# A change to a kernel

A Trainium2 kernel in raw Bass. Each change is traced through the code before it is run; then its result is given, and at the end why.

## The inputs

From the reference program:

~~~python
D_MODEL = 1024
BATCH = 1
SEQ = 256
DEPTH = 2
N_HEADS = 16
HEAD_DIM = D_MODEL // N_HEADS
D_FF = 4 * D_MODEL
N_A_LAYERS = DEPTH // 2
N_B_LAYERS = DEPTH - N_A_LAYERS
MOBA_BLOCK = 256
MOBA_TOPK = 3
MOBA_Q_CHUNK = 16
FOX_Q_BLOCK = 128
RMS_EPS = 1e-6
NEG_INF = -1e30
DEPTH_2 = 1
EXPAND = 2
D_MIX = EXPAND * D_MODEL
D_SSD = D_MIX // 2
D_MLA = D_MIX - D_SSD
SSD_HEAD_DIM = 64
SSD_HEADS = D_SSD // SSD_HEAD_DIM
SSD_GROUPS = 2
SSD_HPG = SSD_HEADS // SSD_GROUPS
SSD_STATE = 128
CONV_WIDTH = 4
CHUNK = 128
MLA_HEADS = 8
QK_NOPE = 64
QK_ROPE = 32
QK_DIM = QK_NOPE + QK_ROPE
V_HEAD = D_MLA // MLA_HEADS
Q_LORA = 384
KV_LORA = 256
ROPE_THETA = 10000.0
Q_BLOCK = 128
D_FF_2 = 2816
N_MOD = 9
EPS = 1e-6
D_CONV = D_SSD + 2 * SSD_GROUPS * SSD_STATE
IN_WIDTHS = (D_SSD, D_SSD, SSD_GROUPS * SSD_STATE, SSD_GROUPS * SSD_STATE,
             SSD_HEADS, Q_LORA, KV_LORA, QK_ROPE)
D_IN_PROJ = sum(IN_WIDTHS)
IN_SPLITS = tuple(int(v) for v in np.cumsum(IN_WIDTHS)[:-1])
def setup_inputs(seed=0):
    out = dict(first_inputs(seed))
    for name, value in second_inputs(seed + 1).items():
        if name != "x":
            out[name + "_2"] = value
    return out
def setup_inputs(seed=0):
    import zlib
    import numpy as np
    out = dict(_drawn_inputs(seed))
    spreads = {}
    factors = {'attn_norm': 8.0,
     'kv_norm': 8.0,
     'mlp_norm': 3.275,
     'final_norm': 2.708,
     'conv_b_2': 7.442,
     'd_skip_2': 7.442,
     'ssd_norm_w_2': 3.302,
     'q_norm_w_2': 8.0,
     'kv_norm_w_2': 3.142,
     'mla_norm_w_2': 3.257,
     'norm_ffn2_2': 3.438}
    for name, (base, spread) in spreads.items():
        noise = np.random.default_rng([zlib.crc32(name.encode()), seed]).standard_normal(out[name].shape)
        drawn = base * np.exp(spread * noise) if base else spread * noise
        out[name] = __import__('jax').numpy.asarray(drawn.astype(out[name].dtype))
    for name, factor in factors.items():
        out[name] = (out[name] * factor).astype(out[name].dtype)
    return out
~~~

## The kernel

This version passes the check below. Parts that the changes do not touch are left out, as marked.

~~~python
import itertools
from contextlib import ExitStack
import numpy as np
import concourse.bass as bass
from concourse import mybir
ALU = mybir.AluOpType
ACT = mybir.ActivationFunctionType
AX_X = mybir.AxisListType.X
F32 = mybir.dt.float32
F32R = mybir.dt.float32r
I32 = mybir.dt.int32
U32 = mybir.dt.uint32
P = 128
S = 256
TT = S // P
D = 1024
CT = D // P
# ... lines 18 to 21 left out
HM = 8
# ... lines 23 to 25 left out
VH = 128
# ... lines 27 to 29 left out
NEG = -1e30
EPS = 1e-6
SEG = S + P
# ... lines 33 to 91 left out
def build(nc, t_in, out):
    g = t_in
    with ExitStack() as ctx:
        def sb(name, shape, dt=F32):
            return ctx.enter_context(nc.sbuf_tensor(name, shape, dt))
        def sem(name):
            return ctx.enter_context(nc.semaphore(name))
# ... lines 99 to 107 left out
        hl = sb("hl", [P, MLP_BODY, 2, S], F32R)
        work = sb("work", [P, 6 * SEG])
        stage = sb("stage", [P, 11264])
# ... lines 111 to 119 stand in the diff
        wf = sb("wf", [P, CT, H])
        wfh = sb("wfh", [P, CT, H], F32R)
        wfl = sb("wfl", [P, CT, H], F32R)
        hb = sb("hb", [P, 4, H])
        modT = sb("modT", [P, 3, 24])
# ... lines 125 to 127 left out
        newt = sb("newt", [P, 5, 4])
# ... lines 129 to 135 left out
        rowc = sb("rowc", [P, SEG], F32R)
        rowf = sb("rowf", [P, SEG])
        selr = sb("selr", [P, H], F32R)
# ... lines 139 to 142 left out
        ps = ctx.enter_context(nc.psum_tensor("ps", [P, 8, 512], F32))
        ah, al = a2[:, :, 0], a2[:, :, 1]
        wflat = work[:]
        hr = wflat[:, 0:512]
        hs = wflat[:, 512:1024]
        tb = wflat[:, 0:2 * SEG].rearrange("p (b n) -> p b n", b=2)
        pb = wflat[:, 2 * SEG:4 * SEG].rearrange("p (b n) -> p b n", b=2)
        pt = wflat[:, 4 * SEG:6 * SEG].rearrange("p (b n) -> p b n", b=2)
        pt4 = xn[:].rearrange("p t n -> p (t n)")[:, 0:4 * SEG].rearrange("p (b n) -> p b n", b=4)
        st = stage[:]
        qx = st[:, 0:4096].rearrange("p (h n) -> p h n", h=H)
        vt = st[:, 4096:6144].rearrange("p (t n) -> p t n", t=TT)
        kx = st[:, 6144:10240].rearrange("p (h n) -> p h n", h=H)
        aslot = st[:, 6144:6144 + ADA_RING * D].rearrange("p (b n) -> p b n", b=ADA_RING)
        aacc = st[:, 6144 + ADA_RING * D:6144 + (ADA_RING + 1) * D]
        rows = aacc.rearrange("p (j n) -> p j n", j=CT)
        z = st[:, 0:2048].rearrange("p (t n) -> p t n", t=TT)
        xsT = st[:, 2048:4096].rearrange("p (c n) -> p c n", c=CT)
        xdt = st[:, 2048:4096].rearrange("p (t n) -> p t n", t=TT)
        tail = st[:, 4096:4096 + TT * TAILW].rearrange("p (t n) -> p t n", t=TT)
        xs = st[:, 4096:6144].rearrange("p (t n) -> p t n", t=TT)
        vm = st[:, 6144:8192].rearrange("p (t n) -> p t n", t=TT)
        qtok = st[:, 8192:9728].rearrange("p (t n) -> p t n", t=TT)
        ktok = st[:, 9728:11264].rearrange("p (t n) -> p t n", t=TT)
# ... lines 167 to 181 stand in the diff
        def conv_buf(u):
            return wflat[:, 512 * (u % 2):512 * (u % 2) + 512].rearrange("p (q n) -> p q n", q=2)
        def conv_w(tap, c):
# ... lines 185 to 190 left out
        x_landed = [sem(f"x_landed{t}") for t in range(TT)]
        first_landed = sem("first_landed")
        first_hi = sem("first_hi")
# ... lines 194 to 200 stand in the diff
        nb_landed = sem("nb_landed")
        const = sem("const")
        rows_T = sem("rows_T")
# ... lines 204 to 237 left out
        r_ready = sem("r_ready")
# ... lines 239 to 262 left out
        a_sum = sem("a_sum")
        a_red = sem("a_red")
        place_done = sem("place_done")
# ... lines 266 to 272 stand in the diff
        sp_in = sem("sp_in")
        sp_exp = sem("sp_exp")
        sp_one = sem("sp_one")
# ... lines 276 to 316 left out
        row_ps = sem("row_ps")
        dec_exp = sem("dec_exp")
        dec_m = sem("dec_m")
# ... lines 320 to 343 left out
        def bank(b, n=512):
            return ps[:, b, 0:n]
# ... lines 346 to 357 left out
        def up_end(n0, i, j, per, body):
            first = n0 + (1 if per == 2 else 2)
            later = n0 + per * j + (0 if per == 2 else 1)
# ... lines 361 to 368 stand in the diff
            return dst[0:DH, 4 * quad + 1:4 * quad + 4:2]
        def unit_size(n):
            if U_TAIL <= n < U_TAIL + 4:
# ... lines 372 to 377 left out
        def load_rows(eng, tbl, names, row0):
            for name, k in names:
                v = g[name]
                src = {1: lambda: v.rearrange("(r n) -> r n", n=P),
# ... lines 382 to 384 left out
                eng.dma_start(rows[row0[name]:row0[name] + k, tbl, :], src).then_inc(landed_, 16)
        block = ctx.enter_context(nc.Block())
        @block.sync
        def _(sp):
            for t in range(TT):
                sp.dma_start(x[:, t], g["x"][0, t * P:(t + 1) * P, :]).then_inc(x_landed[t], 16)
            def load(n, s, src, land=None):
                kn, w = src.shape[1], src.shape[2]
                if not isinstance(n, int) or n >= RING:
                    sp.wait_ge(w_lo, n - RING + 1)
                sp.dma_start(w_view(raw, s, kn, w), src).then_inc(w_landed[s], 16)
# ... lines 396 to 481 left out
        def _(pool):
            G = nc.gpsimd
            n = [0]
            def link(ins):
                n[0] += 1
                ins.then_inc(pstep, 1)
# ... lines 488 to 507 stand in the diff
            link(G.iota(kx[one], pattern=[[0, H], [1, S]], base=0, channel_multiplier=0,
                        allow_small_or_imprecise_dtypes=True))
            for h in range(H):
                slope = float(np.float32(2.0 ** (-8.0 * (h + 1) / H)))
                G.tensor_scalar(kx[one, h], kx[one, h], slope * DH ** 0.5, None, ALU.mult).then_inc(krow_done, 1)
            pool.wait_ge(krow_done, H)
            link(G.memset(place[:], 0.0))
            link(G.tensor_copy(place[:, 96:128], ident[:, 0:32]))
            for q in range(1, 3):
                link(G.tensor_tensor(place[:, 96:128], place[:, 96:128], ident[:, 32 * q:32 * q + 32], ALU.add))
            G.tensor_tensor(place[:, 96:128], place[:, 96:128], ident[:, 96:128], ALU.add).then_inc(place_done, 1)
# ... lines 519 to 536 left out
        def _(act):
# ... lines 538 to 572 left out
            def gained(stage_name, dst, gain, shift=None, npairs=4, bank_of=TBANK, ntiles=CT, first=0):
                for j in range(first, npairs):
# ... lines 575 to 578 left out
                    for q in range(n):
                        c = 2 * j + q
                        n0 = P if stage_name == "mix" and j == 0 else 0
                        src = ps[:, bank_of[j], q * S + n0:(q + 1) * S]
# ... lines 583 to 592 left out
            def scale_rows(idx):
                act.wait_ge(r_ready, idx + 1)
                A.activation(xn[:, 1], x[:, 1], ACT.Copy, scale=newt[:, 2, 1:2]).then_inc(xn1_done, 1)
# ... lines 596 to 609 left out
            def root(b, t):
                act.wait_ge(m_part, 2 * b + t + 1)
                A.activation(newt[:, 1, t:t + 1], newt[:, 0, t:t + 1], ACT.Sqrt).then_inc(root_part, 1)
# ... lines 613 to 625 left out
            def part_norm(b, ahead=None):
                root_table()
                for t in range(TT):
# ... lines 629 to 638 left out
                    A.activation(xn[:, t, cols], (xn if b == 0 else x)[:, t, cols], ACT.Copy,
                                 scale=newt[:, 2, t:t + 1]).then_inc(xn_act, 1)
            def plain(h0, j, dst):
                act.wait_ge(pv_done, h0 + 4 * (j + 1))
                A.activation(dst, by_c(bank(4 + j % 2)), ACT.Copy).then_inc(in_hi, 1)
# ... lines 644 to 652 left out
            def p_copy(hg, h):
# ... lines 654 to 656 left out
                A.activation(pt[:, h % 2], bank(2 + h % 2, SEG), ACT.Copy).then_inc(p_copied, 1)
            def w_copy(hg, h):
# ... lines 659 to 661 left out
                A.activation(pt4[:, h % 4], bank(2 + h % 2, SEG), ACT.Copy).then_inc(p_copied, 1)
# ... lines 663 to 677 left out
            def conv_silu(u):
                act.wait_ge(conv_acc, u + 1)
                dst = xsT[:, 2 * u:2 * u + 2] if u < 4 else bc[:, 2 * (u - 4):2 * (u - 4) + 2]
                A.activation(dst, conv_buf(u), ACT.Silu).then_inc(conv_out, 1)
            def kv_copy(half):
                act.wait_ge(w_used, U_KV[half] + 1)
                src = banks(0, 768).rearrange("p (h n) -> p h n", h=4)
                A.activation(ktok[:, 0].rearrange("p (h n) -> p h n", h=HM)[:, 4 * half:4 * half + 4, 0:NOPE],
                             src[:, :, 0:NOPE], ACT.Copy)
                A.activation(vm[:, 0].rearrange("p (h n) -> p h n", h=HM)[:, 4 * half:4 * half + 4],
                             src[:, :, NOPE:192], ACT.Copy).then_inc(mq_tok, 1)
# ... lines 689 to 705 left out
            def tok_copy(idx, b0, dst):
                act.wait_ge(w_used, TOK_END[idx])
                act.wait_ge(r_ready, idx + 1)
                A.activation(dst, banks(b0, dst.shape[1]), ACT.Copy, scale=newt[:, 2, 0:1]).then_inc(tok_copied, 1)
            def chunk(cs, used_units, b, silu, buf):
# ... lines 711 to 715 left out
                if silu:
                    A.activation(hr, bank(b), ACT.Silu).then_inc(gated, 1)
                    act.wait_ge(h_sq, cs1)
                    A.activation(hh[:, buf].rearrange("p c n -> p (c n)"), hs, ACT.Copy).then_inc(h_hi, 1)
                else:
                    A.activation(hr, bank(b), ACT.Relu).then_inc(gated, 1)
# ... lines 722 to 793 left out
            act.wait_ge(ident_done, 1)
# ... lines 795 to 918 left out
            A.activation(rowc[0:H], rowf[0:H], ACT.Copy).then_inc(crow_hi, 1)
            act.wait_ge(r_ready, 3)
            A.activation(xn[:, 1], xn[:, 1], ACT.Copy, scale=newt[:, 2, 1:2]).then_inc(mla_act, 1)
            act.wait_ge(ac_done, 1)
            for h in range(H):
                act.wait_ge(row_ps, h + 1)
                if h >= 2:
                    act.wait_ge(dec_m, h - 1)
                b = h % 2
                A.activation(tb[:, b, 0:S], bank(b, S), ACT.Exp, bias=nac[:, 0, h:h + 1])
                A.activation(tb[:, b, S:SEG], ps[:, b, S:SEG], ACT.Exp, bias=nac[:, 1, h:h + 1]).then_inc(dec_exp, 1)
# ... lines 930 to 949 left out
            for t in range(TT):
# ... lines 951 to 954 left out
                A.activation(x[:, t, 0:512], hs if t == 0 else hr, ACT.Copy, scale=newt[:, 2, t:t + 1]).then_inc(out_act, 1)
# ... lines 956 to 958 left out
        def _(dve):
# ... lines 960 to 962 left out
            def link(ins):
                n[0] += 1
                ins.then_inc(dstep, 1)
                dve.wait_ge(dstep, n[0])
# ... lines 967 to 987 left out
            def rstd(cols, width, ready=None):
                m, guess, y, p = (newt[:, k, 0:cols] for k in range(4))
                link(V.tensor_scalar(m, sums[:, 0:cols], 1.0 / width, EPS, ALU.mult, ALU.add))
                link(V.tensor_scalar(guess.bitcast(U32), m.bitcast(U32), 1, None, ALU.logical_shift_right))
                link(V.tensor_scalar(y.bitcast(I32), guess.bitcast(I32), -1.0, float(0x5F3759DF), ALU.mult, ALU.add))
                for step in range(3):
                    link(V.scalar_tensor_tensor(p, y, -0.5, m, ALU.mult, ALU.mult))
                    link(V.tensor_tensor(p, p, y, ALU.mult))
                    ins = V.scalar_tensor_tensor(y, p, 1.5, y, ALU.add, ALU.mult)
                    if step < 2 or ready is None:
                        link(ins)
                if ready is not None:
                    norms[0] += 1
                    ins.then_inc(ready, 1)
                    dve.wait_ge(ready, norms[0])
# ... lines 1003 to 1012 stand in the diff
            def norm(j):
                dve.wait_ge(sq_done, 2 * j + 2)
                r = rstd(2, D, r_ready)
# ... lines 1016 to 1018 left out
            def gained(stage_name, hi, lo, gain, shift=None, npairs=4, bank_of=TBANK, ntiles=CT, first=0):
                for j in range(first, npairs):
# ... lines 1021 to 1029 left out
                    elif shift is None:
                        for q in range(min(2, ntiles - 2 * j)):
                            c = 2 * j + q
                            src = ps[:, bank_of[j], q * S:(q + 1) * S]
                            ins = V.scalar_tensor_tensor(lo[:, c], src, gain(c), hi[:, c].bitcast(F32),
# ... lines 1035 to 1040 left out
            def first_tile(hi, lo, c):
                src = tmp2[:, 0, c * S:(c + 1) * S]
                link(V.tensor_copy(hi[:, c], src))
                return V.tensor_tensor(lo[:, c], src, hi[:, c].bitcast(F32), ALU.subtract)
# ... lines 1045 to 1049 left out
            def plain(stage_name, j, hi, lo):
                dve.wait_ge(in_hi, PAIR0[stage_name] + j + 1)
                V.tensor_tensor(lo, by_c(bank(4 + j % 2)), hi.bitcast(F32), ALU.subtract).then_inc(in_ready, 1)
            def qk_copy(n0, m):
                dve.wait_ge(w_used, n0 + QK_POS[m] + 1)
                dst, quad = (qx if m % 2 else kx), m // 2
                for odd, heads_ in ((0, even_heads), (1, odd_heads)):
                    r = rB[DH * odd:DH * odd + DH].unsqueeze(1).to_broadcast([DH, 2, S])
                    ins = V.tensor_tensor(heads_(dst, quad), qk_half(m, odd), r, ALU.mult)
                ins.then_inc(qk_copied, 1)
            def tok_copy(idx, b0, dst):
                dve.wait_ge(w_used, TOK_END[idx])
                V.tensor_scalar(dst, banks(b0 + 2, dst.shape[1]), newt[:, 2, 1:2], None, ALU.mult).then_inc(tok_copied2, 1)
            def head_max(hg, h, src, scale):
                b = h % 2
                V.tensor_tensor_reduce(src[:, 0:P], src[:, 0:P], maskv[:, P:S], 1.0, LOWEST, ALU.add, ALU.max, mx[:, b, 0:1])
                link(V.tensor_tensor_reduce(src[:, P:SEG], src[:, P:SEG], maskv[:], 1.0, LOWEST, ALU.add, ALU.max,
# ... lines 1067 to 1070 left out
            def o_part(h0, lo, hi):
# ... lines 1072 to 1075 left out
                src = lambda t: ps[:, 7, t * VH:t * VH + VH] if hi == HM else ps[:, 6 - 2 * half + t, 0:n]
                for t in range(TT):
                    V.tensor_tensor(xn[:, t, lo * VH:hi * VH].rearrange("p (h n) -> p h n", n=VH),
                                    src(t).rearrange("p (h n) -> p h n", n=VH),
                                    rinv[:, t, lo:hi].unsqueeze(2).to_broadcast([P, hi - lo, VH]),
                                    ALU.mult).then_inc(o_ready, 1)
            def block_heads(n0, h0, att, stage_name):
                scale = DH ** -0.5
                def p_max(h):
                    dve.wait_ge(scored, h0 + h + 1)
                    head_max(h0 + h, h, bank(h % 2, SEG), scale)
                def normalise(h):
                    dve.wait_ge(exped, h0 + h + 1)
                    link(V.reciprocal(rinv[:, :, h:h + 1], rs[:, :, h:h + 1]))
                    w = pb[:, h % 2]
                    V.tensor_scalar(w[:, 0:P], w[:, 0:P], rinv[:, 0, h:h + 1], None, ALU.mult)
                    V.tensor_scalar(w[:, P:SEG], w[:, P:SEG], rinv[:, 1, h:h + 1], None,
# ... lines 1093 to 1115 left out
            def mla_heads(h0, scale):
                for h in range(HM):
                    dve.wait_ge(scored, h0 + h + 1)
                    head_max(h0 + h, h, bank(h % 2, SEG), scale)
# ... lines 1120 to 1127 stand in the diff
                dve.wait_ge(conv0, u + 1)
                for k in range(1, 4):
                    for q in range(2):
# ... lines 1131 to 1146 left out
            def residual(idx, t, v):
# ... lines 1148 to 1152 left out
                V.tensor_tensor(xv, xv, bank(WO_BANK[t][v]), ALU.add).then_inc(x_ready if v else x_half, 1)
# ... lines 1154 to 1159 left out
            def scaled_residual_halves(idx, k):
                for t in range(TT):
                    residual_wait(idx, t)
                    for v, done_ in ((0, x_half), (1, x_ready)):
                        xv = x[:, t, v * 512:v * 512 + 512]
                        V.scalar_tensor_tensor(xv, bank(2 * t + v), rsq[:, k, t:t + 1], xv,
                                               ALU.mult, ALU.add).then_inc(done_, 1)
            def rsqrt(t, parts):
                m, guess, y, w, z = (newt[:, k, t:t + 1] for k in range(5))
                q1, q2 = newt[:, 3, 2 + t:3 + t], newt[:, 4, 2 + t:3 + t]
# ... lines 1170 to 1181 left out
            def part_rstd(b, t):
                m, y, r, half = newt[:, 0, t:t + 1], newt[:, 3, t:t + 1], newt[:, 2, t:t + 1], newt[:, 4, t:t + 1]
                w = newt[:, 3, 2 + t:3 + t]
                a0, a1 = (sums[:, 2 * t + v:2 * t + v + 1] for v in range(2))
                dve.wait_ge(sq_part, 2 * b + t + 1)
                if b == 0:
                    g0, g1 = (sums[:, 4 + 2 * t + v:5 + 2 * t + v] for v in range(2))
                    e = newt[:, 1, 2 + t:3 + t]
# ... lines 1190 to 1264 left out
            def chunk(cs, b, silu, buf):
# ... lines 1266 to 1268 left out
                if silu:
                    V.tensor_tensor(hs, hr, bank(b + 1), ALU.mult).then_inc(h_sq, 1)
# ... lines 1271 to 1383 left out
            def ada_fold(b):
                dve.wait_ge(a_sum, b * CT + CT)
                dst = afold[:, bass.ds(b * 32, 32)] if not isinstance(b, int) else afold[:, b * 32:b * 32 + 32]
                V.tensor_reduce(dst, aacc.rearrange("p (m i) -> p m i", i=32), axis=AX_X, op=ALU.add,
                                apply_transpose=True).then_inc(a_red, 1)
            def ada_out():
                w0, n_ = COL_B["b_ada_2"], CT * (ADA0 + ADA1)
                dve.wait_ge(a_cols, 1)
                V.tensor_tensor(modT[:].rearrange("p k n -> p (k n)"), ps[:, 7, 0:n_], vB[:, w0:w0 + n_],
                                ALU.add).then_inc(a_out, 1)
                dve.wait_ge(a_out, 1)
            def modulation(k, normw):
# ... lines 1396 to 1405 stand in the diff
            def log1p(k):
                dve.wait_ge(sp_exp, k)
# ... lines 1408 to 1414 left out
            def rows_lo(k):
                dve.wait_ge(crow_hi, k)
                V.tensor_tensor(rowc[32:32 + H], rowf[0:H], rowc[0:H].bitcast(F32), ALU.subtract).then_inc(crow_done, 1)
# ... lines 1418 to 1423 left out
            V.tensor_copy(vA[:, 0:na], bank(1, na)).then_inc(vecs, 1)
# ... lines 1425 to 1430 left out
            dve.wait_ge(w_hi, 1)
            V.tensor_tensor(wlo[:, 0, 1024:UNIT], raw[:, 0, 1024:UNIT], whi[:, 0, 1024:UNIT].bitcast(F32),
# ... lines 1433 to 1439 stand in the diff
            qk_copy(U_ATT0, 0)
            splits(3)
# ... lines 1442 to 1451 left out
            V.tensor_tensor(selr[:], ident[:, 0:H], ident[:, 32:32 + H], ALU.add).then_inc(sel_done, 1)
            dve.wait_ge(const, 1)
# ... lines 1454 to 1471 left out
            link(V.tensor_tensor(by_t(sm[:, 0]), by_t(bank(3, TT * H)), hb[:, 0:1].to_broadcast([P, TT, H]), ALU.add))
# ... lines 1473 to 1485 left out
            norm_sq(3, 1)
            mlp(U_MLP1, CHUNK0["mlp1"], ADA0, ADA1)
# ... lines 1488 to 1494 stand in the diff
                return lambda c: mgain[:, k, c:c + 1], lambda c: modT[:, k, c:c + 1]
            gained("ffn1", ah, al, *mod(0), bank_of=FFN_BANK)
# ... lines 1497 to 1508 left out
            link(V.tensor_tensor(by_t(sm[:, 0]), tail[:, :, DT0:DT0 + H], hb[:, 1:2].to_broadcast([P, TT, H]), ALU.add))
# ... lines 1510 to 1512 left out
            r = rstd(4, KVL)
# ... lines 1514 to 1536 left out
            for t in range(TT):
                q1, q2 = qt4[:, t, :, NOPE:NOPE + 16], qt4[:, t, :, NOPE + 16:QK]
                w4 = [rope[:, k, P * t:P * t + P].rearrange("p (h j) -> p h j", h=HM) for k in range(4)]
                for k, (u, w) in enumerate(((q1, 1), (q2, 0), (q2, 1), (q1, 0))):
                    ins = V.tensor_tensor(w4[k], u, sc[:, w, t:t + 1].to_broadcast([P, HM, 16]), ALU.mult)
# ... lines 1542 to 1548 left out
            def kv_copy(half):
                dve.wait_ge(w_used, U_KV[half] + 1)
                src = banks(2, 768).rearrange("p (h n) -> p h n", h=4)
                V.tensor_copy(kt4[:, 1, 4 * half:4 * half + 4, 0:NOPE], src[:, :, 0:NOPE])
                V.tensor_copy(vm[:, 1].rearrange("p (h n) -> p h n", h=HM)[:, 4 * half:4 * half + 4],
                              src[:, :, NOPE:192]).then_inc(mq_tok2, 1)
# ... lines 1555 to 1568 left out
            V.scalar_tensor_tensor(by_t(sm[:, 6]), by_t(sm[:, 5]), -1.0,
                                   aexp[:].unsqueeze(1).to_broadcast([P, TT, H]), ALU.mult, ALU.mult).then_inc(ssd_in, 1)
# ... lines 1571 to 1576 left out
            for t in range(TT):
                wide = [a[:, t:t + 1].to_broadcast([P, HM, 16]) for a in r4]
# ... lines 1579 to 1596 left out
            for t in range(TT):
                ins = V.tensor_tensor(by_head(xdt[:, t]), by_head(xs[:, t]),
                                      by_t(sm[:, 5])[:, t].unsqueeze(2).to_broadcast([P, H, DH]), ALU.mult)
            ins.then_inc(xdt_done, 1)
            dve.wait_ge(xdt_done, 1)
            for t in range(TT):
                ins = V.tensor_tensor(by_head(xs[:, t]), by_head(xs[:, t]),
                                hb[:, 3].unsqueeze(2).to_broadcast([P, H, DH]), ALU.mult)
# ... lines 1605 to 1609 left out
            V.tensor_copy(rowf[0:H, S:SEG], ps[0:H, 3, P:S]).then_inc(row_f, 1)
            V.tensor_scalar(sm[:, 7], bank(2, TT * H), -1.0, None, ALU.mult).then_inc(ac_done, 1)
# ... lines 1612 to 1614 left out
            link(V.tensor_tensor(sums[:, 0:2], sums[:, 0:2], sums[:, 4:6], ALU.add))
            r = rstd(2, D, r_ready)
            V.tensor_scalar(xn[:, 0], xn[:, 0], r[:, 0:1], None, ALU.mult).then_inc(mla_done, 1)
# ... lines 1618 to 1624 stand in the diff
            V.tensor_tensor(z[:, 1, 512:D], z[:, 1, 512:D], bank(4), ALU.add).then_inc(z_raw, 1)
            gate_copy(1, 1.0)
            def add_half(t, v):
                cols = slice(512 * v, 512 * v + 512)
                link(V.tensor_tensor(xs[:, t, cols], xs[:, t, cols], bank(Y_BANK[v][t]), ALU.add))
                return V.tensor_tensor(xs[:, t, cols], xs[:, t, cols], z[:, t, cols], ALU.mult)
            for h in range(H):
# ... lines 1632 to 1638 stand in the diff
                    if h == 10:
                        dve.wait_ge(z_done, 1)
                    add_half((h - 10) // 2, 0)
# ... lines 1642 to 1647 left out
            r = rstd(4, 512)
            for t in range(TT):
                for gr in range(2):
                    half = xs[:, t, 512 * gr:512 * gr + 512]
                    ins = V.tensor_scalar(half, half, r[:, 2 * t + gr:2 * t + gr + 1], None, ALU.mult)
# ... lines 1653 to 1659 stand in the diff
            up_split(U_FFN2 + 1, 2)
            swiglu(U_FFN2, CHUNK0["ffn2"])
            dve.wait_ge(gate_done, 3)
            dve.wait_ge(nb_landed, 32)
            def scaled_out(t):
                V.scalar_tensor_tensor(x[:, t, 512:D], x[:, t, 512:D], newt[:, 2, t:t + 1], nB[:, 512:D],
# ... lines 1666 to 1678 left out
        def _(pe):
# ... lines 1680 to 1818 left out
            def transposes(src, ready, bank_of=TBANK, ntiles=CT, before=None):
                for t in range(TT):
                    if isinstance(ready[t], tuple):
                        pe.wait_ge(*ready[t])
                    for c in range(ntiles):
# ... lines 1824 to 1828 left out
                        ins = T.transpose(o, src[:, t, c * P:(c + 1) * P], ident[:])
                        if t == TT - 1 and (c % 2 == 1 or c == ntiles - 1):
                            ins.then_inc(tr_done, 1)
            def raw_T(j, before=None, bank_of=TBANK):
# ... lines 1833 to 1841 stand in the diff
                    for c in range(CT):
                        T.transpose(ps[:, FFN_BANK[c // 2], (c % 2) * S:(c % 2) * S + P], xn[:, 0, c * P:(c + 1) * P],
                                    ident[:])
                transposes(xn, [(xn_act, 2 * b + 1), {0: (xn_dve, b + 1), 4: (xn_act, 2 * b + 2)}], FFN_BANK)
            def mla_heads(h0):
                def weights_T(h):
# ... lines 1848 to 1850 left out
                    for k in range(3):
                        ins = T.transpose(ps[:, 2 + h % 2, k * P:(k + 1) * P], pb[:, h % 2, k * P:(k + 1) * P], ident[:])
                    ins.then_inc(p_tr, 1)
                def values(h):
# ... lines 1855 to 1869 left out
                    T.matmul(o[1], pth[:, S:SEG], v[1], start=False, stop=True).then_inc(pv_done, 1)
# ... lines 1871 to 1877 left out
            def wo_part(n, t, v, c, first, last):
# ... lines 1879 to 1881 left out
                o = bank(WO_BANK[t][v])
# ... lines 1883 to 1885 left out
            def block_heads(n0, h0, att, stage_name, qh, ql):
# ... lines 1887 to 1892 left out
                def weights_T(h):
# ... lines 1894 to 1898 left out
                    for k in range(3):
                        ins = T.transpose(ps[:, 2 + h % 2, k * P:(k + 1) * P], pb[:, h % 2, k * P:(k + 1) * P], ident[:])
                    ins.then_inc(p_tr, 1)
                def values(h):
# ... lines 1903 to 1912 left out
                    for o, w, v in pair:
                        T.matmul(o[:, P:S], v[1], w[:, S:SEG], start=False, stop=True).then_inc(pv_done, 1)
                def fill(h):
# ... lines 1916 to 1927 left out
                for h in range(H):
                    if h == 0:
                        score(2)
                        weights_T(0)
                        fill(0)
                    elif h < WOVEN:
                        weights_T(h)
                        fill(h)
# ... lines 1936 to 1958 left out
            def pair_score(h):
                o = bank(h % 2, SEG)
                q, k = qx[0:DH + 1, h], kx[0:DH + 1, h]
                T.matmul(o[:, 0:P], q[:, 0:P], k[:, 0:P], start=True, stop=True)
                return T.matmul(o[:, P:SEG], q[:, P:S], k, start=True, stop=True)
            def mla_score(h):
                o = bank(h % 2, SEG)
                k = kTm[h // 4][0:QK, h % 4]
                T.matmul(o[:, 0:P], qTm[0:QK, h, 0:P], k[:, 0:P], start=True, stop=True)
                return T.matmul(o[:, P:SEG], qTm[0:QK, h, P:S], k, start=True, stop=True)
            def ada_cols():
                n_ = CT * (ADA0 + ADA1)
                pe.wait_ge(a_red, ADA0 + ADA1)
                pe.wait_ge(place_done, 1)
                for q in range(4):
# ... lines 1974 to 1984 stand in the diff
                    for c in range(CT - 4 * t):
                        if c == 0:
# ... lines 1987 to 1989 left out
                        ins = T.transpose(ps[:, O_BANK[c // 2], (c % 2) * S + t * P:(c % 2) * S + (t + 1) * P],
                                          x[:, t, c * P:(c + 1) * P], ident[:])
                        if t == 1 and c % 2 == 1:
                            ins.then_inc(tr_done, 1)
            def late_T(j):
                pe.wait_ge(x_ready, TT * j)
                for c in range(4, CT):
                    ins = T.transpose(ps[:, O_BANK[c // 2], (c % 2) * S + P:(c % 2) * S + 2 * P],
                                      x[:, 1, c * P:(c + 1) * P], ident[:])
# ... lines 1999 to 2017 left out
            def wide_unit(n, s, b):
                unit_wait(n)
                wh, wl = w_view(whi, s, CT, AW), w_view(wlo, s, CT, AW)
                for m in range(AW // P):
                    for c in range(CT):
                        T.matmul(bank(b + m), wh[:, c, m * P:(m + 1) * P], a2[:, c].rearrange("p k n -> p (k n)"),
                                 start=(c == 0), stop=False)
                    for c in range(CT):
                        ins = T.matmul(bank(b + m, S), wl[:, c, m * P:(m + 1) * P], ah[:, c], start=False,
# ... lines 2027 to 2104 left out
            pe.wait_ge(ident_done, 1)
# ... lines 2106 to 2109 left out
            T.transpose(ps[:, 1, 0:na], rows[0:na, 0, :], ident[0:na, 0:na]).then_inc(rows_T, 1)
# ... lines 2111 to 2113 left out
            for m in range(3):
                if m == 2:
                    pe.wait_ge(const, 1)
# ... lines 2117 to 2119 left out
                    T.transpose(ps[:, 4, P:P + NB], rows[0:NB, 1, :], ident[0:NB, 0:NB]).then_inc(rows_T, 1)
# ... lines 2121 to 2146 left out
            for u in range(3):
                if u == 2:
# ... lines 2149 to 2151 left out
                    T.matmul(ps[0:H, 3, P:S], lf[:, 1], cum[:, 0:P], start=False, stop=True).then_inc(crow_ps, 1)
# ... lines 2153 to 2212 left out
            def heads_T(src):
                for h in range(HM):
                    for t in range(TT):
                        ins = T.transpose(ps[0:QK, h // 2, (h % 2) * S + t * P:(h % 2) * S + (t + 1) * P],
                                          src[:, t, h * QK:(h + 1) * QK], ident[:])
# ... lines 2218 to 2239 left out
            for t in range(TT):
                for c in range(CT):
                    ins = T.transpose(ps[:, 2 * t + c // 4, (c % 4) * P:(c % 4 + 1) * P],
                                      xsT[:, c, t * P:(t + 1) * P], ident[:])
# ... lines 2244 to 2255 left out
            z_part(2, 0, bank(4), True, False)
            z_part(2, 1, bank(5), True, True).then_inc(w_used, 1)
# ... lines 2258 to 2261 left out
            z_part(3, 0, bank(4), False, True).then_inc(z_half, 1)
# ... lines 2263 to 2265 left out
            T.matmul(ps[:, 2, 0:H], cum[:, 0:P], a[:, 0], start=True, stop=True)
            T.matmul(ps[:, 2, H:2 * H], cum[:, P:S], a[:, 0], start=True, stop=False)
            T.matmul(ps[:, 2, H:2 * H], cum[:, 0:P], a[:, 1], start=False, stop=True)
            T.matmul(ps[0:H, 3, 0:S], a[:, 0], cum[:], start=True, stop=False)
            T.matmul(ps[0:H, 3, P:S], a[:, 1], cum[:, 0:P], start=False, stop=True).then_inc(ac_ps, 1)
            pe.wait_ge(conv_out, 6)
            for gr in range(2):
                b_g, c_g = bc[:, gr], bc[:, 2 + gr]
                T.matmul(ps[:, gr, 0:S], b_g[:, 0:P], c_g, start=True, stop=True)
                ins = T.matmul(ps[:, gr, S:SEG], b_g[:, P:S], c_g[:, P:S], start=True, stop=True)
# ... lines 2276 to 2282 stand in the diff
            def decay_rows(h):
# ... lines 2284 to 2292 stand in the diff
            pe.wait_ge(z_raw, 2)
            transposes(xn, [(mla_done, 1), (mla_act, 1)], MLA_BANK)
            pe.wait_ge(xdt_done, 1)
            for h in range(H):
                if h + 2 < H:
                    decay_rows(h + 2)
                pe.wait_ge(dec_m, h + 1)
# ... lines 2300 to 2305 left out
                m_, v = pb[:, h % 2], [xdt[:, t, h * DH:(h + 1) * DH] for t in range(TT)]
                T.matmul(ps[:, Y_BANK[half][0], cols], m_[:, 0:P], v[0], start=True, stop=True)
                T.matmul(ps[:, Y_BANK[half][1], cols], m_[:, P:S], v[0], start=True, stop=False)
                T.matmul(ps[:, Y_BANK[half][1], cols], m_[:, S:SEG], v[1], start=False, stop=True).then_inc(y_done, 1)
# ... lines 2310 to 2319 left out
            gate_rows(2, (0, 1))
# ... lines 2321 to 2344 left out
~~~

## The check

Each version is built for the chip and then run in the instruction-level simulator with its race detector on. The run must end, and the outputs must be finite and agree with the reference within bounds. A version can fail by a data race, a semaphore race, a deadlock, NaN or inf, wrong values, a read of memory that it has not written, or a refusal by the build. The simulator fills memory that was never written with NaN and refuses most reads of bytes that still belong to an earlier tile. The race detector takes semaphore waits and drains, with what follows from them, as order. Queue order serves between TensorE's matmuls and transposes, except in the row-tile case below; on another engine it does not order a compute instruction's write after an earlier compute instruction's read, whatever the distance. It also counts as data races, when nothing orders them, two engines on one PSUM bank and 32-partition quadrant, reads included; two matmuls from different row tiles of one tiling mode into one bank and quadrant; and two Pool instructions in which different Q7 cores both read or both write the same 16 partitions, the cores being counted from each operand's start partition. A wait on an engine's compute instruction covers its earlier compute instructions. Most reads of SBUF or PSUM bytes last written under another tensor's name are refused, padding included.

## Change 1, to the kernel above

~~~diff
--- before.py
+++ after.py
@@ -111,9 +111,7 @@
         gB = sb("gB", [P, D])
         nB = sb("nB", [P, D])
         ident = sb("ident", [P, P])
-        identr = sb("identr", [P, P], F32R)
         maskv = sb("maskv", [P, S])
-        maskt = sb("maskt", [P, P], F32R)
         cum = sb("cum", [P, S])
         vA = sb("vA", [P, NA])
         vB = sb("vB", [P, NB])
@@ -167,15 +165,12 @@
         qTm = st[:, 8192:10240].rearrange("p (h n) -> p h n", h=HM)
         kTm = [st[:, 10240:11264].rearrange("p (h n) -> p h n", h=4), gB[:].rearrange("p (h n) -> p h n", h=4)]
         cb = st[:, 8192:8192 + 2 * SEG].rearrange("p (g n) -> p g n", g=2)
-        diag = st[:, 9216:10240].rearrange("p (c n) -> p c n", c=CT)
-        mix_diag = st[:, 10240:11264].rearrange("p (c n) -> p c n", c=CT)
         sq_scratch = st[:, 9216:10240].rearrange("p (t n) -> p t n", t=TT)
         bc = nB[:].rearrange("p (c n) -> p c n", c=4)
         p_low, p_full = wflat[:, 1024:1536], wflat[:, 1536:2048]
         tmp2 = wflat[:, 1024:2048].rearrange("p (b n) -> p b n", b=2)
         rope = wflat[:, 1024:2048].rearrange("p (k n) -> p k n", k=4)
         rB = gB[:, 0:S]
-        rdiag = wflat[:, 1024:1024 + S].rearrange("p (t n) -> p t n", t=TT)
         g_low, g_full, u_low, u_full = (st[:, 4096 + 512 * k:4608 + 512 * k] for k in range(4))
         fscr = st[:, 0:4096].rearrange("p (k n) -> p k n", k=8)
         nac = sm[:, 7, :].rearrange("p (t h) -> p t h", t=TT)
@@ -194,7 +189,6 @@
         first_lo = sem("first_lo")
         gain_landed = sem("gain_landed")
         ident_done = sem("ident_done")
-        rdiag_done = sem("rdiag_done")
         rrow_ps = sem("rrow_ps")
         rows_landed = sem("rows_landed")
         small_landed = sem("small_landed")
@@ -266,7 +260,6 @@
         a_cols = sem("a_cols")
         a_out = sem("a_out")
         mod_done = sem("mod_done")
-        diag_done = sem("diag_done")
         gate_ps = sem("gate_ps")
         gate_done = sem("gate_done")
         f_done = sem("f_done")
@@ -361,8 +354,6 @@
             return (first if j == 0 else later) if isinstance(i, int) else i * (per * body) + later
         def qk_half(m, odd):
             return ps[DH * odd:DH * odd + DH, QK_BANK[m]].rearrange("p (c n) -> p c n", c=2)
-        def outer_blocks(o):
-            return o.rearrange("p (k n) -> p k n", k=3)[:, 0:3:2]
         def even_heads(dst, quad):
             return dst[0:DH, 4 * quad:4 * quad + 3:2]
         def odd_heads(dst, quad):
@@ -488,20 +479,16 @@
                 pool.wait_ge(pstep, n[0])
             link(G.memset(ident[:], 0.0))
             link(G.memset(cum[:], 1.0))
-            link(G.affine_select(out=ident[:], in_=ident[:], compare_op=ALU.not_equal, fill=1.0, base=0,
-                                 pattern=[[-1, P]], channel_multiplier=1))
-            G.tensor_copy(identr[:], ident[:]).then_inc(ident_done, 1)
+            G.affine_select(out=ident[:], in_=ident[:], compare_op=ALU.not_equal, fill=1.0, base=0,
+                            pattern=[[-1, P]], channel_multiplier=1).then_inc(ident_done, 1)
             link(G.affine_select(out=cum[:, 0:P], in_=cum[:, 0:P], compare_op=ALU.is_ge, fill=0.0, base=0,
                                  pattern=[[1, P]], channel_multiplier=-1))
             link(G.memset(work[:, 0:P], 0.0))
             link(G.affine_select(out=work[:, P:2 * P], in_=work[:, 0:P], compare_op=ALU.is_ge, fill=NEG, base=0,
                                  pattern=[[-1, P]], channel_multiplier=1))
-            link(G.affine_select(out=work[:, 2 * P:3 * P], in_=work[:, 0:P], compare_op=ALU.is_ge, fill=NEG, base=0,
-                                 pattern=[[1, P]], channel_multiplier=-1))
             G.memset(rowc[:].bitcast(F32), 0.0)
             G.memset(maskv[:, 0:P], 0.0)
-            G.tensor_copy(maskv[:, P:S], work[:, P:2 * P])
-            G.tensor_copy(maskt[:], work[:, 2 * P:3 * P]).then_inc(const, 1)
+            G.tensor_copy(maskv[:, P:S], work[:, P:2 * P]).then_inc(const, 1)
             one = slice(DH, DH + 1)
             pool.wait_ge(const, 1)
             link(G.memset(qx[one], 1.0))
@@ -1003,10 +990,7 @@
                 return y
             def norm_row(j, k):
                 dve.wait_ge(sq_done, 2 * j + 2)
-                r = rstd(2, D, r_ready)
-                for t in range(TT):
-                    ins = V.tensor_scalar(rdiag[:, t], ident[:], r[:, t:t + 1], None, ALU.mult)
-                ins.then_inc(rdiag_done, 1)
+                rstd(2, D, r_ready)
             def r_row(k):
                 dve.wait_ge(rrow_ps, k + 1)
                 link(V.tensor_copy(rB, ps[:, 3, S:2 * S]))
@@ -1120,8 +1104,6 @@
                     if h == 2:
                         dve.wait_ge(z_half, 1)
                         V.tensor_copy(z[:, :, 512:D], ps[:, 4:6]).then_inc(z_raw, 1)
-                    if h == 3:
-                        gate_diag(1, mix_diag)
                 for part in O_PARTS:
                     o_part(h0, *part)
             def conv_taps(u):
@@ -1396,10 +1378,6 @@
                 w0 = COL_A[normw]
                 V.scalar_tensor_tensor(mgain[:, k], modT[:, k, CT:2 * CT], 1.0, vA[:, w0:w0 + CT],
                                        ALU.add, ALU.mult).then_inc(mod_done, 1)
-            def gate_diag(k, dst=diag):
-                V.tensor_tensor(dst, ident[:].unsqueeze(1).to_broadcast([P, CT, P]),
-                                modT[:, k, 2 * CT:3 * CT].unsqueeze(2).to_broadcast([P, CT, P]),
-                                ALU.mult).then_inc(diag_done, 1)
             def gate_copy(k, factor):
                 dve.wait_ge(gate_ps, k + 1)
                 V.tensor_scalar(gB[:], banks(5, D), factor, None, ALU.mult).then_inc(gate_done, 1)
@@ -1433,7 +1411,6 @@
                             ALU.subtract).then_inc(w_lo, 1)
             done[0] = 1
             splits(1)
-            dve.wait_ge(ident_done, 1)
             norm_row(0, 0)
             splits(2)
             r_row(0)
@@ -1488,7 +1465,6 @@
             ada_out()
             for k, normw in enumerate(("norm_ffn1_2", "norm_mix_2", "norm_ffn2_2")):
                 modulation(k, normw)
-            gate_diag(0)
             splits(U_FFN1)
             gained_parts(3, 1)
             def mod(k):
@@ -1618,7 +1594,8 @@
             rows_lo(1)
             dve.wait_ge(cb_ps, 1)
             for gr in range(2):
-                ins = V.tensor_copy(cb[:, gr], bank(gr, SEG))
+                V.tensor_tensor(cb[:, gr, 0:S], bank(gr, S), cum[:], ALU.mult)
+                ins = V.tensor_tensor(cb[:, gr, S:SEG], ps[:, gr, S:SEG], cum[:, 0:P], ALU.mult)
             ins.then_inc(cb_done, 1)
             dve.wait_ge(w_used, U_Z + 4)
             dve.wait_ge(z_raw, 1)
@@ -1632,7 +1609,7 @@
                 dve.wait_ge(dec_exp, h + 1)
                 if h >= 2:
                     dve.wait_ge(y_done, h - 1)
-                V.tensor_tensor(pb[:, h % 2], tb[:, h % 2], cb[:, h // CT], ALU.mult).then_inc(dec_m, 1)
+                V.scalar_tensor_tensor(pb[:, h % 2], tb[:, h % 2], 1.0, cb[:, h // CT], ALU.min, ALU.mult).then_inc(dec_m, 1)
                 if 1 <= h <= 4:
                     gained("mla", bh, bl, gcol("mla_norm_w_2"), first=h - 1, npairs=h, bank_of=MLA_BANK)
                 if h in (10, 12):
@@ -1653,7 +1630,6 @@
                 ins.then_inc(y_ready, 1)
             splits(U_OUT + 4)
             gained("ssd", ah, al, gcol("ssd_norm_w_2"))
-            gate_diag(2)
             splits(U_FFN2)
             gated_parts(5, PART["ffn2"])
             gained("ffn2", ah, al, *mod(2), bank_of=FFN_BANK)
@@ -1833,9 +1809,11 @@
                 transposes(x, [{0: (x_half, TT * (j - 1) + t + 1), 4: (x_ready, 2 * (j - 1) + t + 1)}
                                for t in range(TT)], bank_of, before=before)
             def r_rows(k):
-                pe.wait_ge(rdiag_done, k + 1)
-                T.matmul(ps[:, 3, S:2 * S], cum[:, P:S], rdiag.rearrange("p t n -> p (t n)"), start=True,
-                         stop=True).then_inc(rrow_ps, 1)
+                pe.wait_ge(r_ready, k + 1)
+                for t in range(TT):
+                    ins = T.transpose(ps[:, 3, S + t * P:S + (t + 1) * P], newt[:, 2, t:t + 1].to_broadcast([P, P]),
+                                      ident[:])
+                ins.then_inc(rrow_ps, 1)
             def part_T(b):
                 pe.wait_ge(xn_act, 2 * b + 1)
                 for _ in range(3):
@@ -1974,11 +1952,11 @@
                     ins = T.matmul(ps[:, 7, 0:n_], place[:, 96 - 32 * q:224 - 32 * q], afold[:, q:4 * n_:4],
                                    start=(q == 0), stop=(q == 3))
                 ins.then_inc(a_cols, 1)
-            def gate_rows(k, b, src=diag):
-                pe.wait_ge(diag_done, k + 1)
-                for q in range(2):
-                    ins = T.matmul(bank(b[q]), cum[:, P:S],
-                                   src[:, 4 * q:4 * q + 4].rearrange("p c n -> p (c n)"), start=True, stop=True)
+            def gate_rows(k, b):
+                pe.wait_ge(a_out, 1)
+                for c in range(CT):
+                    gate_c = modT[:, k, 2 * CT + c:2 * CT + c + 1].to_broadcast([P, P])
+                    ins = T.transpose(ps[:, b[c // 4], (c % 4) * P:(c % 4 + 1) * P], gate_c, ident[:])
                 ins.then_inc(gate_ps, 1)
             def early_T(j):
                 for t in range(TT):
@@ -2276,7 +2254,7 @@
             ins.then_inc(cb_ps, 1)
             pe.wait_ge(o_ready, 4)
             z_part(3, 1, bank(4), True, True).then_inc(w_used, 1)
-            gate_rows(1, (5, 6), mix_diag)
+            gate_rows(1, (5, 6))
             pe.wait_ge(crow_done, 1)
             pe.wait_ge(cb_done, 1)
             pe.wait_ge(sel_done, 1)
@@ -2284,9 +2262,7 @@
                 if h >= 2:
                     pe.wait_ge(dec_exp, h - 1)
                 o = bank(h % 2, SEG)
-                T.matmul(o, selr[:, h:h + 1].to_broadcast([P, P]), rowc[:], start=True, stop=False)
-                T.matmul(outer_blocks(o), identr[:], maskt[:].unsqueeze(1).to_broadcast([P, 2, P]), start=False,
-                         stop=True).then_inc(row_ps, 1)
+                T.matmul(o, selr[:, h:h + 1].to_broadcast([P, P]), rowc[:], start=True, stop=True).then_inc(row_ps, 1)
             for h in range(2):
                 decay_rows(h)
             pe.wait_ge(row_f, 2)
~~~

### Trace

1. Hunks in order.
- Allocations `identr`, `maskt` and views `diag`, `mix_diag`, `rdiag`, `outer_blocks` go; semaphores `rdiag_done`, `diag_done` go.
- Pool: `ident_done` moves to the unlinked `affine_select` on `ident`; the second mask select goes; `const` moves to the `maskv` copy.
- DVE: `norm_row` is reduced to `rstd`; `gate_diag` and its three calls go; `dve.wait_ge(ident_done, 1)` goes.
- DVE: `cb` becomes banks 0/1 times `cum`; `pb` becomes `min(tb, 1.0) * cb`.
- PE: `r_rows` waits on `r_ready` and transposes broadcast `newt[:, 2, t]` into bank 3; `gate_rows` waits on `a_out` and transposes broadcast `modT` columns; `decay_rows` loses its mask matmul.

2. Pool. `link(G.memset(ident[:], 0.0))` still precedes the select. Does Pool's later read `ident[:, 0:32]` for `place` stay ordered? The next instruction, the `cum` select, is linked, and a wait on an engine's compute instruction covers its earlier compute instructions; the linked `cum` select therefore orders it. `const` fires on the last instruction of the group, after `G.memset(rowc...)` and `G.memset(maskv[:, 0:P])`, so it still covers both; the count stays 1.

3. Removed `dve.wait_ge(ident_done, 1)`. DVE still reads `ident` in `V.tensor_tensor(selr[:], ident[:, 0:H], ident[:, 32:32 + H], ...)`, which stands before `dve.wait_ge(const, 1)`. Is it ordered after the Pool write? `r_row(0)` comes earlier and waits `rrow_ps >= 1`; PE raises that from a transpose issued after `pe.wait_ge(ident_done, 1)`. The chain Pool → PE → DVE supplies the order. `cum` is read by DVE only after `dve.wait_ge(const, 1)`, which covers its select.

4. `r_rows(k)` counts. Before, `norm_row` call number k raised `rdiag_done` to k+1. Now PE waits `r_ready >= k + 1`, raised by `rstd(..., r_ready)` as `norms[0]`. For k = 0 the first `rstd` is `norm_row(0, 0)`, value 1. ACT waits `r_ready >= 3` for the MLA norm, so two increments precede it; `tok_copy(idx)` waits `idx + 1`, which fits `norm_row` calls 0 and 1 giving values 1 and 2. The call sites in between are left out. Semaphore increments are self-waited by DVE (`dve.wait_ge(ready, norms[0])`), one source only.

5. Write-after-read on `newt[:, 2]`. PE now reads `y = newt[:, 2, 0:2]`. Can a later `rstd` overwrite it before the transposes finish? DVE runs `norm_row(0, 0)`, `splits(2)`, `r_row(0)`; `r_row` waits `rrow_ps`, which sits on the last transpose, and matmuls complete in order per the Trainium skill, "TensorE: Matmul & The Clock Gate". The wait in `r_row` closes it for k = 0; the k = 1 placement is left out. Values: `in[p, j] = r_t[p]`, so `out[j, S + t*P + p] = r_t[p]`, the same as ones times `diag(r_t)`. Columns 256..383 and 384..511 of bank 3, as before. Operand is fp32 in SBUF, output fp32 in PSUM. A zero-step operand on PE appears already as `selr[:, h:h + 1].to_broadcast([P, P])` in a matmul; whether a transpose takes one, the Trainium skill does not say. This stays an open build risk.

6. `gate_rows`. `modT` is written once by `ada_out`, which raises `a_out` to 1; `pe.wait_ge(a_out, 1)` orders the read. c = 0 writes bank `b[0]` columns 0..127, c = 3 columns 384..511, c = 4 bank `b[1]` columns 0..127, c = 7 columns 384..511: `out[j, c*128 + p] = modT[p, k, 16 + c]`, equal to the old product. Each transpose overwrites its own columns, nothing accumulates. Did `diag_done` also guard the banks? For k = 1 `gate_diag` stood at `h == 3`, after the DVE copy of `ps[:, 4:6]` at `h == 2`. PE still waits `o_ready >= 4` before `gate_rows(1, (5, 6))`, and `o_part` follows that copy on DVE; this wait orders bank 5. For k = 2, `gate_diag(2)` followed `gained("ssd", ...)`; the PE lines around `gate_rows(2, (0, 1))` and the k = 0 call are left out.

7. `cb` masking. `bank(gr, S)` holds keys of tile 0 on partitions against queries 0..255; `cum[:]` is 1 where column ≥ partition in 0..127 and 1 in 128..255. `ps[:, gr, S:SEG]` times `cum[:, 0:P]` masks the second diagonal block. One PSUM input and one SBUF input each, legal. Writes go to disjoint columns 0..255 and 256..383; `cb_done` on the last instruction covers all four. Is `cum` intact? PE reads it in the `ac_ps` matmuls just before, and no printed line writes it later.

8. `decay_rows(h)` without the mask. Bank `h % 2` now holds `rowc` rows h and 32 + h summed and broadcast: the cumulative sum `ac[i]` over the query column, for all 384 columns, with `start=True, stop=True`. ACT then runs `A.activation(tb[:, b, 0:S], bank(b, S), ACT.Exp, bias=nac[:, 0, h:h + 1])` with `nac = -ac[j]` from `V.tensor_scalar(sm[:, 7], bank(2, TT * H), -1.0, ...)`. The argument is `ac[i] - ac[j]`. `sm[:, 6] = (sm[:, 5] * -1.0) * aexp` is negative (dt times exp of A_log), so `ac` falls monotonically. For i ≥ j the argument is ≤ 0. For i < j in the two diagonal blocks it was `NEG` plus that, giving 0; it is now the positive sum of `dt * aexp` over j − i steps, up to 127 steps.

9. Does that overflow? fp32 `exp` overflows above about 88.7, that is a mean `dt * aexp` above 88.7 / 127 ≈ 0.70 per step for the corner i = 0, j = 127. The draws of `dt_bias` and `A_log` are not printed. With a softplus of a projection of order one, dt is near 0.7, and with 16 heads whose `aexp` exceeds 1 for at least one head, the sum passes 88.7; even dt = 0.1 with `aexp` = 8 gives 101. For such a head `tb` receives +inf from the ACT `Exp`. The DVE step `min(tb, 1.0) * cb` turns inf into 1.0 and then 0 by the masked `cb`, so no NaN reaches `pb`: min comes first, and 1.0 × 0 = 0. On kept positions exp ≤ 1 up to rounding, and the clamp changes nothing material. The outputs remain finite; the inf exists only in `tb`. Semaphores `row_ps`, `dec_exp`, `dec_m` keep one increment per h: h = 2 waits `dec_exp >= 1`, h = 15 waits 14, unchanged.

10. Weighing. No printed line shows a race, deadlock or wrong value; the removed waits are covered by `rrow_ps`, `o_ready` and `const`, with the k = 0 and k = 2 gate banks unseen. The likely event is +inf written to `tb` by the unmasked `Exp`, on every schedule once one head decays fast enough; it is clamped one instruction later, but it turns up on the way. Below it rank a bank race at `gate_rows(2, (0, 1))` and a build refusal of the broadcast transpose. The forecast is a failure by inf on the way, with a real chance of passing if the decay is small or only outputs are tested.

Verdict before the run: it produces NaN or inf (chance of passing: 42 in 100).

### Result

The version produced NaN or inf.

~~~text
NonfiniteError: dt.float32@ps_set+256:[[4096, 128], [1, 128]]_acted has 74 nonfinite elements, 0.45166015625%
~~~

## Trying a fix

Steps 8 to 10 found it: `ps` offset 256, with width 128, is `ps[:, 0, S:SEG]` for an even `h`, and its unmasked `ACT.Exp` gives 74 nonfinite values of 16384 (0.4517%). The repair must bound the argument before `Exp`; a later `ALU.min` cannot.

~~~diff
--- before.py
+++ after.py
@@ -113,4 +113,5 @@
         ident = sb("ident", [P, P])
         maskv = sb("maskv", [P, S])
+        dec_bias = sb("dec_bias", [P, TT * H])
         cum = sb("cum", [P, S])
         vA = sb("vA", [P, NA])
@@ -310,4 +311,5 @@
         row_ps = sem("row_ps")
         dec_exp = sem("dec_exp")
+        dec_arg = sem("dec_arg")
         dec_m = sem("dec_m")
         y_done = sem("y_done")
@@ -913,6 +915,9 @@
                     act.wait_ge(dec_m, h - 1)
                 b = h % 2
-                A.activation(tb[:, b, 0:S], bank(b, S), ACT.Exp, bias=nac[:, 0, h:h + 1])
-                A.activation(tb[:, b, S:SEG], ps[:, b, S:SEG], ACT.Exp, bias=nac[:, 1, h:h + 1]).then_inc(dec_exp, 1)
+                A.activation(tb[:, b, 0:S], bank(b, S), ACT.Relu, scale=-1.0, bias=dec_bias[:, h:h + 1])
+                A.activation(tb[:, b, S:SEG], ps[:, b, S:SEG], ACT.Relu, scale=-1.0,
+                             bias=dec_bias[:, H + h:H + h + 1]).then_inc(dec_arg, 1)
+                act.wait_ge(dec_arg, h + 1)
+                A.activation(tb[:, b], tb[:, b], ACT.Exp, scale=-1.0).then_inc(dec_exp, 1)
                 if 1 <= h <= 4:
                     gained("mla", bh, col(vA, COL_A, "mla_norm_w_2"), first=h - 1, npairs=h, bank_of=MLA_BANK)
@@ -1585,4 +1590,5 @@
             V.tensor_copy(rowf[0:H, 0:S], ps[0:H, 3, 0:S])
             V.tensor_copy(rowf[0:H, S:SEG], ps[0:H, 3, P:S]).then_inc(row_f, 1)
+            V.tensor_copy(dec_bias[:], bank(2, TT * H))
             V.tensor_scalar(sm[:, 7], bank(2, TT * H), -1.0, None, ALU.mult).then_inc(ac_done, 1)
             dve.wait_ge(mla_sq, 2)
~~~

`Relu` of `ac[j] - ac[i]` is never negative, so `Exp` with scale -1.0 stays at or below about 1; kept positions keep their value and `cum` zeroes the rest. `dec_arg` orders the two passes over `tb`, and `dec_exp` still ends both PSUM reads. `dec_bias` takes 128 bytes per partition, less than the removed tensors freed. The main remaining risk is a bank race at `gate_rows(2, (0, 1))`, which the first failure may have hidden. Chance of passing: 77 in 100.

The patched version passed the check.

The patched version passed, in the simulator and not on a chip, so the bounded argument cures the overflow. The mask matmul stays out. Each head pays a third activation and a `dec_arg` wait, and `tb` no longer holds `Exp` straight from PSUM. With `Exp` at or below about 1, `ALU.min` does next to nothing, and `sm[:, 7]` has no printed reader through `nac`. The bank race that the forecast feared at `gate_rows(2, (0, 1))` did not show.

## Why change 1 failed

The rule comes from the message: an activation's own result has to be finite, so a clamp in a later instruction comes too late. Before the change `maskt` put `NEG` onto the masked positions of `outer_blocks(o)`, which made `Exp` give 0 there.

On a chip (not run) likely only the checker objects: the code clamps an inf or large value to 1.0 and multiplies by a zeroed `cb`.

The trace in hindsight. Steps 8 and 9 decided it: the positive argument once the mask matmul was gone, and the threshold of 88.7 over up to 127 steps. Step 9's sizes of dt and `aexp` were guesses, since the draws are not printed; the result confirms only that overflow occurs.

Steps 4 to 6 rested in part on left-out lines: the calls of `r_rows`, a further call of `norm_row`, and the lines around the calls of `gate_rows`. The patched version keeps the broadcast transposes and `gate_rows(2, (0, 1))` without `diag_done`, so the build refusal and the bank race named in step 10 are not faults for this check; the chip is not settled by that. The doubt whether only outputs are tested is settled: the result of an activation is tested too.

To carry over. When a change moves a causal mask from an additive `NEG` before an `Exp` to a clamp and a 0/1 multiply after it, compute the largest argument at the formerly masked positions and compare it with about 88.7. This check rejects the inf at the activation, before any later clamp acts; where the largest argument exceeds that threshold, a bound on it has to stand before the `Exp`.
